# A change to a kernel

A Trainium2 kernel in raw Bass. Each change is traced through the code before it is run; then its result is given, and at the end why.

## The inputs

From the reference program:

~~~python
D_MODEL = 1024
BATCH = 1
SEQ = 256
DEPTH = 1
GRID_W = 64
CTX_LEN = 256
HEAD_DIM = 64
ROPE_THETA = 10000.0
NORM_EPS = 1e-6
Q_BLOCK = 128
DIFF_HEADS = 4
DIFF_V_DIM = 2 * HEAD_DIM
DIFF_WIDTH = DIFF_HEADS * DIFF_V_DIM
GQA_Q_HEADS = 8
GQA_KV_HEADS = 2
GQA_GROUP = GQA_Q_HEADS // GQA_KV_HEADS
GQA_WIDTH = GQA_Q_HEADS * HEAD_DIM
MIX_WIDTH = DIFF_WIDTH + GQA_WIDTH
GQA_KV_WIDTH = GQA_KV_HEADS * HEAD_DIM
IN_COLS = 3 * DIFF_WIDTH + GQA_WIDTH + 2 * GQA_KV_WIDTH
_IN_SPLITS = (DIFF_WIDTH, 2 * DIFF_WIDTH, 3 * DIFF_WIDTH,
              3 * DIFF_WIDTH + GQA_WIDTH, 3 * DIFF_WIDTH + GQA_WIDTH + GQA_KV_WIDTH)
PEER_HEADS = 8
PEER_N_KEYS = 128
PEER_N_EXPERTS = PEER_N_KEYS * PEER_N_KEYS
PEER_QUERY_DIM = 256
PEER_HALF = PEER_QUERY_DIM // 2
PEER_TOPK = 16
PEER_CHUNK = 128
CONV_WIDTH = 512
CONV_K = 31
HGRN_HEADS = 4
HGRN_DK = 128
HGRN_DV = 128
HGRN_KW = HGRN_HEADS * HGRN_DK
HGRN_VW = HGRN_HEADS * HGRN_DV
CHUNK = 64
MEM_LEN = 256
XA_HEADS = 4
TOP_K = 2
def setup_inputs(seed=0):
    out = dict(first_inputs(seed))
    for name, value in second_inputs(seed + 1).items():
        if name != "x":
            out[name + "_2"] = value
    return out
def setup_inputs(seed=0):
    import zlib
    import numpy as np
    out = dict(_drawn_inputs(seed))
    spreads = {}
    factors = {'norm1_g': 5.014,
     'norm2_g': 5.535,
     'diff_lq1': 8.0,
     'diff_subln_g': 2.946,
     'gqa_q_norm_g': 8.0,
     'gqa_k_norm_g': 8.0,
     'norm_mix_g_2': 3.256,
     'conv_ln_g_2': 25.837,
     'conv_ln_b_2': 28.834,
     'hgrn_onorm_g_2': 7.222,
     'norm_xa_g_2': 8.0,
     'norm_mem_g_2': 4.026,
     'router_group_b_2': 64.0,
     'router_expert_b_2': 29.304,
     'final_norm_g_2': 7.861,
     'diff_lq2': 2.9,
     'conv_b_2': 8.0,
     'norm_ffn_g_2': 8.0,
     'router_group_w_2': 2.99,
     'router_expert_w_2': 2.887,
     'moe_w_gate_2': 2.777}
    for name, (base, spread) in spreads.items():
        noise = np.random.default_rng([zlib.crc32(name.encode()), seed]).standard_normal(out[name].shape)
        drawn = base * np.exp(spread * noise) if base else spread * noise
        out[name] = jnp.asarray(drawn.astype(out[name].dtype))
    for name, factor in factors.items():
        out[name] = (out[name] * factor).astype(out[name].dtype)
    return out
~~~

## The kernel

This version passes the check below. Parts that the changes do not touch are left out, as marked.

~~~python
import math
from contextlib import ExitStack
import numpy as np
import concourse.bass as bass
from concourse import mybir
F32 = mybir.dt.float32
F32R = mybir.dt.float32r
U32 = mybir.dt.uint32
I32 = mybir.dt.int32
ALU = mybir.AluOpType
ACT = mybir.ActivationFunctionType
AX = mybir.AxisListType.X
P = 128
D = 1024
KT = D // P
T = 256
# ... lines 17 to 24 left out
CONV_K, CC = 31, 512
# ... lines 26 to 34 left out
LEVELS = 7
# ... lines 36 to 54 left out
    units = [("mod", n) for n in range(16)] + W_IN_UNITS + [("out", n) for n in range(8)]
    units += [("wq", n) for n in range(EARLY, 16)]
    return units + [("xk", n) for n in range(8)] + [("xv", n) for n in range(8)]
def plan_second():
    units = []
    for two in range(2):
# ... lines 61 to 68 stand in the diff
IN_SPLIT = [("dk", i) for i in range(4)] + [("gk", 0)] + [("gq", i) for i in range(4)] + [("dv", 0), ("dv", 2)]
HIGH_AT = ((0, 0), (0, 1), (1, 0), (1, 1), (0, 0), (0, 1), (1, 0), (1, 1), (0, 0), (1, None), (0, None))
HIGH_FREE = {4: ("dk", 0), 5: ("dk", 1), 6: ("dk", 2), 7: ("dk", 3), 8: ("gk", 0), 9: ("gq", 2), 10: ("gq", 3)}
LEAD_AT = {4: (4,), 5: (5,), 6: (6,), 7: (7,), 8: (8,), 11: (9,), 12: (10,)}
MOD_REST = 32
PIECES, SLOTS, PHASES = 6, 10, 5
SECOND_ACT = [u for u in SECOND if u[0] not in ("co", "ho", "mix", "xq", "xo")]
BETWEEN = SECOND[SECOND.index(("g", 0)):][:16]
SPLIT = BETWEEN + [(what, i) for what, a, b in (("co", 0, 4), ("ho", 0, 4), ("mix", 0, 8), ("xq", 0, 8), ("xo", 0, 8)) for i in range(a, b)]
PARTS_AT = (0, 0, 3, 3, 3, 3, 2, 2)
PARTS = [sum(PARTS_AT[:n]) for n in range(LEVELS + 2)]
# ... lines 80 to 84 left out
for _n, _w in (("ident", 128), ("iota", 128), ("ones", 128), ("before", 128), ("halves", 128), ("swap", 128),
# ... lines 86 to 91 left out
for _n, _w in (("b_mod", 48), ("norm1_g", 8), ("norm2_g", 8), ("final_norm_g", 8), ("norm_mix_g", 8),
               ("norm_xa_g", 8), ("norm_mem_g", 8), ("norm_ffn_g", 8), ("conv_b", 4), ("conv_ln_g", 4),
               ("conv_ln_b", 4), ("lb", 8), ("onorm_g", 1), ("subln_g", 1), ("gq_g", 1), ("gk_g", 1),
# ... lines 95 to 98 left out
FAMILIES = {
    "vector_marks": (("cs_zeroed", 1), ("eps_ready", 1), ("ones_ready", 1), ("sq1_summed", 2), ("picks_ready", 1), ("lprod_ready", 1), ("gs1_ready", 1), ("gk_normed", 1), ("rest_taken", 1), ("gq_normed", 2), ("mod_taken", 1), ("od_normed", 1), ("pair_ident_ready", 1), ("od1_normed", 1), ("memn_ready", 1), ("fg2_ready", 1), ("fg_mix_ready", 1), ("lbd_ready", 1), ("h3_lo_ready", 1), ("f_ready", 1), ("kk_ready", 1), ("conv_ready", 1), ("conv_centred", 1), ("conv_normed", 1), ("router_scaled", 1), ("bias5_ready", 1), ("logitT_ready", 1), ("chosen_ready", 1),),
    "scalar_marks": (("cs_ready", 1), ("mod_rows_taken", 4), ("lam_exp", 1), ("h3_hi_ready", 1), ("lb_ready", 1), ("logf_ready", 1), ("ms2_taken", 1), ("cross_ready", 1), ("exp5_ready", 1),),
    "tensor_marks": (("mod1_ready", 1), ("lam_sums", 1), ("cross_mm", 1), ("logits_mm", 1), ("logits_turned", 1), ("places_mm", 1),),
    "score_products_done": (("scores_ready", 32), ("xscores_ready", 4)),
    "value_products_done": (("pv_ready", 16), ("xpv_ready", 4)),
    "probabilities_ready": (("P_ready", 16), ("xP_ready", 4)),
    "maxima_ready": (("nmax_ready", 32), ("xmax_ready", 4)),
    "exponentials_ready": (("exp_ready", 32), ("xexp_ready", 4)),
    "squares_ready": (("sq1_ready", 2), ("sqg_ready", 5), ("sqo_ready", 1), ("sq2_ready", 8), ("sqo1_ready", 1), ("sq2b_ready", 1), ("sqm_ready", 1), ("sqx_ready", 8), ("sqh_ready", 2), ("sqc_ready", 1), ("sqn_ready", 8), ("part5_ready", 2), ("ss5_ready", 1)),
    "deviation_ready": (("std1_ready", 1), ("stdg_ready", 3), ("stdo_ready", 1), ("std2_ready", 1), ("stdo1_ready", 1), ("std2b_ready", 1), ("stdm_ready", 1), ("stdx_ready", 1), ("stdc_ready", 1), ("stdh_ready", 2), ("std2n_ready", 1), ("stdn_ready", 1), ("std5_ready", 2), ("part5_scaled", 2), ("std6_ready", 2)),
    "sums_ready": (("ss1_ready", 1), ("ssg_ready", 3), ("sso_ready", 1), ("ss2_ready", 1), ("sso1_ready", 1), ("ss2b_ready", 1), ("ssm_ready", 1), ("ssx_ready", 1), ("ms2_ready", 1), ("meanc_ready", 1), ("varc_ready", 1), ("ssh_ready", 2), ("ssn_ready", 1)),
    "h_ready": (("h_x_ready", 8), ("H3_ready", 8), ("xq_taken", 8), ("h_tok_ready", 3)),
    "x_ready": (("x1_ready", 16), ("x2_ready", 8), ("x2n_ready", 8), ("x3_ready", 8), ("x4_ready", 8), ("x5_ready", 4)),
    "high_parts_ready": (("cv_hi_ready", 1), ("och_hi_ready", 2), ("mix_hi_ready", 4), ("h4_hi_ready", 8), ("xo_hi_ready", 4)),
    "low_parts_ready": (("cv_lo_ready", 1), ("och_lo_ready", 2), ("mix_lo_ready", 4), ("h4_lo_ready", 8), ("xo_lo_ready", 4)),
    "vectors_in": (("mem_in", 16), ("masks_in", 16), ("final_in", 16)),
}
FAMILY, BASE = {}, {}
for _f, _stages in FAMILIES.items():
    _at = 0
# ... lines 120 to 122 left out
def base(name):
    return BASE[name]
def build(nc, t):
    ctx = ExitStack()
    with ctx:
# ... lines 128 to 133 left out
        def S(name):
            name = FAMILY.get(name, name)
            if name not in sems:
                sems[name] = ctx.enter_context(nc.semaphore(name))
            return sems[name]
        def three(ap, n):
            return ap.rearrange("p (a b) -> p a b", a=n)
# ... lines 141 to 147 left out
        X = sb("X", KT * T)
        H = sb("H", KT * T)
# ... lines 150 to 153 left out
        bank = [ctx.enter_context(nc.psum_tensor(f"bank{i}", [P, 512], F32)) for i in range(8)]
# ... lines 155 to 157 left out
        def v(name, i=0, n=1):
            a, _ = VEC[name]
            return vec[:, a + i:a + i + n]
        def area(start, cols):
            return big[:, start:start + cols]
        ident, ones, halves, swap = cst("ident"), cst("ones"), cst("halves"), cst("swap")
        Xv, Hv = three(X[:], KT), three(H[:], KT)
        mod3 = three(modT[:], 48)
        eps = small[:, 0:1]
# ... lines 167 to 237 left out
        rs2n = area(18048, 256)
        eps2 = small[:, 659:660]
        up = area(0, 4 * (CONV_K - 1 + T)).rearrange("p (c t) -> p c t", c=4)
        cv = area(1152, 1024).rearrange("p (c t) -> p c t", c=4)
# ... lines 242 to 246 left out
        gg = three(area(7296, 1024), 4)
# ... lines 248 to 256 left out
        cv_hi, och_hi, cv_lo, och_lo = (three(split_parts[:, 1024 * a:1024 * (a + 1)], 4) for a in range(4))
# ... lines 258 to 267 left out
        gcs, grs = three(work[:, 0:2048], KT), three(work[:, 2048:4096], KT)
# ... lines 269 to 271 left out
        sqc = three(area(8320, 1024), 4)
        sgate = cv
        mean, rstdc = area(9344, 256), area(9600, 256)
# ... lines 275 to 349 left out
        def second_done(eng, what, i):
            eng.wait_ge(S("second_unit_done"), SECOND.index((what, i)) + 1)
# ... lines 352 to 354 left out
        def second_bank(what, i):
            return bank[SECOND.index((what, i)) % 4]
# ... lines 357 to 503 left out
        def _(act):
            chain = [0]
            def link(ins):
                chain[0] += 1
                ins.then_inc(S("act_own"), 1)
                act.wait_ge(S("act_own"), chain[0])
# ... lines 510 to 512 left out
            def set_table(func):
                act.activation(table_spare, eps, func)
# ... lines 515 to 527 left out
            for k in range(KT):
                act.wait_ge(S("normed1"), k + 1)
                act.activation(hAll[:, k, 0:T], hAll[:, k, 0:T], ACT.Identity, scale=gs_c[:, k:k + 1],
                               bias=mod3[:, k, 1:2]).then_inc(S("h_ctx_ready"), 1)
# ... lines 532 to 549 left out
            for n, (what, i) in enumerate(W_IN_UNITS):
# ... lines 551 to 563 left out
                if n in (11, 14, 15):
                    j = (11, 14, 15).index(n)
                    act.wait_ge(S("ssg_ready"), base("ssg_ready") + j + 1)
                    act.activation((rsk, rsg[:, 0:512], rsg[:, 512:1024])[j], bank[6][:], ACT.Sqrt, scale=1.0 / HD,
                                   bias=eps).then_inc(S("stdg_ready"), 1)
# ... lines 569 to 574 left out
            def exps(i):
                slot = P_slot(i)
                for r in range(2):
# ... lines 578 to 581 left out
                    act.activation(Pb[:, slot, r, :], bank[score_bank(i, r)][:], ACT.Exp, scale=HD ** -0.5,
                                   bias=nmx[:, c:c + 1], accum_out=rsum[:, c:c + 1]).then_inc(S("exp_ready"), 1)
# ... lines 584 to 596 left out
            def root_od1():
                act.wait_ge(S("sso1_ready"), base("sso1_ready") + 1)
                act.activation(rs_od, bank[2][:], ACT.Sqrt, scale=1.0 / P, bias=eps).then_inc(S("stdo1_ready"), 1)
            def square_x1(ks):
                for k in ks:
                    act.wait_ge(S("x1_ready"), base("x1_ready") + k + 1)
                    act.activation(sq2[0][:, k, :], Xv[:, k, 0:P], ACT.Square).then_inc(S("sq2_ready"), 1)
            def square_x1_last():
                act.wait_ge(S("x1_ready"), base("x1_ready") + 16)
                act.activation(sq2[1], Xv[:, :, P:T], ACT.Square).then_inc(S("sq2b_ready"), 1)
            def root_x1(tt):
                name = ("ss2_ready", "ss2b_ready")[tt]
                act.wait_ge(S(name), base(name) + 1)
                act.activation(rs2, bank[7 - tt][:, 0:P], ACT.Sqrt, scale=1.0 / D, bias=eps).then_inc(
                    S(("std2_ready", "std2b_ready")[tt]), 1)
            def shift_h2(tt):
                for k in range(KT):
                    act.wait_ge(S("h2_scaled"), 8 * tt + k + 1)
                    h = Hv[:, k, tt * P:(tt + 1) * P]
                    act.activation(h, h, ACT.Identity, bias=mod3[:, 24 + k, 0:1]).then_inc(S("h2_ready"), 1)
            def take_query(m):
# ... lines 618 to 624 left out
                act.activation(qh[:, m % 2, of(tiles)], bank[4][:, of(tiles)], ACT.Copy).then_inc(S("qh_ready"), 1)
# ... lines 626 to 635 left out
            def take_x_pairs(tt, bs):
                for b in bs:
                    act.wait_ge(S("x_pairs_turned"), 4 * tt + b + 1)
                    act.activation(x_pairs[tt][:, b // 2, (b % 2) * 512:(b % 2 + 1) * 512], bank[2 * tt + b % 2][:], ACT.Copy).then_inc(S("x_pairs_ready"), 1)
            def take_gate(s):
                act.wait_ge(S("gate_turned"), s + 1)
                a = PTOP * (s % 2)
                act.activation(gate_r[:, a:a + PTOP].rearrange("p (j g) -> p g j", g=2),
                               bank[7][:, 32:48].rearrange("p (g j) -> p g j", g=2), ACT.Copy).then_inc(S("gate_taken"), 1)
# ... lines 645 to 656 left out
            def weigh(b):
# ... lines 658 to 665 left out
                act.activation(diag[:, b % DIAGS, :], pair_ident, ACT.Copy, scale=weights[:, c]).then_inc(S("diag_ready"), 1)
            def take_y(tt, halves):
# ... lines 668 to 671 left out
                for half in halves:
                    act.activation(y_rows[tt][:, half * 512:(half + 1) * 512], bank[2 * tt + half][:], ACT.Copy).then_inc(S("y_rows_ready"), 1)
# ... lines 674 to 704 left out
            for b in range(BLOCKS):
# ... lines 706 to 735 left out
                if s == 6:
                    if c == 5:
                        act.wait_ge(S("mem_in"), base("mem_in") + 16)
                        act.activation(sqm, memn, ACT.Square).then_inc(S("sqm_ready"), 1)
                    if c == 11:
                        act.wait_ge(S("ssm_ready"), base("ssm_ready") + 1)
                        act.activation(rsm, bank[5][:, 0:T], ACT.Sqrt, scale=1.0 / D, bias=eps).then_inc(S("stdm_ready"), 1)
# ... lines 743 to 747 left out
                if (s, c) == (PH + 1, 0):
                    act.wait_ge(S("x2_first_ready"), KT)
                    act.activation(sqx0, Xv[:, :, 0:P], ACT.Square).then_inc(S("sqx_first_ready"), 1)
                if (s, c) == (PH + 1, 6):
                    act.wait_ge(S("ssx_first_ready"), 1)
                    act.activation(rs2n[:, 0:P], bank[6][:, P:T], ACT.Copy)
                    act.activation(rsx[:, 0:P], bank[6][:, 0:P], ACT.Sqrt, scale=1.0 / D, bias=eps2).then_inc(S("stdx_first_ready"), 1)
# ... lines 755 to 757 left out
            for k in range(KT):
                act.wait_ge(S("x2_ready"), base("x2_ready") + k + 1)
                act.activation(sqx1[:, k, :], Xv[:, k, P:T], ACT.Square).then_inc(S("sqx_ready"), 1)
            act.wait_ge(S("ssx_ready"), base("ssx_ready") + 1)
            act.activation(rsx[:, P:T], bank[1][:, 0:P], ACT.Sqrt, scale=1.0 / D, bias=eps2).then_inc(S("stdx_ready"), 1)
# ... lines 763 to 767 left out
            def take2(units):
                for what, i in units:
                    second_done(act, what, i)
                    src = second_bank(what, i)[:, 0:T]
                    out, func = out2[what](i)
                    act.activation(out, three(src, TT) if what == "i" else src, func).then_inc(S("taken2"), 1)
            act.wait_ge(S("H3_ready"), base("H3_ready") + KT)
            act.activation(h_hi, Hv, ACT.Copy).then_inc(S("h3_hi_ready"), 1)
            def lead2(m):
                n = SECOND.index(SPLIT[m])
                pair_landed(act, PAIRS1 + n // 2)
                if m >= 2:
                    second_done(act, *SPLIT[m - 2])
                act.activation(w_hi[m % 2], second_unit(n), ACT.Copy).then_inc(S("w2_hi_ready"), 1)
# ... lines 782 to 785 left out
            take2([("f", i) for i in range(4)])
            act.wait_ge(S("f_ready"), base("f_ready") + 1)
            act.activation(DE, ff.rearrange("p c t -> p (c t)"), ACT.Ln).then_inc(S("logf_ready"), 1)
            take2([("ca", 2), ("cg", 2)])
            act.wait_ge(S("dist_ready"), 1)
            act.activation(DE, DE, ACT.Exp).then_inc(S("decay_ready"), 1)
            take2([("ca", 3), ("cg", 3)])
            take2([("q", i) for i in range(4)])
            for lev in range(LEVELS + 2):
                if 1 <= lev <= LEVELS:
                    act.wait_ge(S("dist_ready"), lev + 1)
                    act.activation(DE, DE, ACT.Exp).then_inc(S("decay_ready"), 1)
                if lev == 0:
                    lead2(0)
                    lead2(1)
                    act.wait_ge(S("ms2_ready"), base("ms2_ready") + 1)
# ... lines 802 to 841 stand in the diff
                act.activation(mix_hi[:, 2 * i:2 * i + 2, :], gcs[:, 2 * i:2 * i + 2, :], ACT.Copy).then_inc(S("mix_hi_ready"), 1)
            for k in range(KT):
                if k < KT - 1:
                    lead2(26 + k)
                act.wait_ge(S("x3_ready"), base("x3_ready") + k + 1)
                act.activation(sqn[:, k, :], Xv[:, k, :], ACT.Square).then_inc(S("sqn_ready"), 1)
                act.activation(h_hi[:, k, :], Xv[:, k, :], ACT.Copy, scale=v("norm_xa_g", k)).then_inc(S("h4_hi_ready"), 1)
                if k == KT - 1:
                    lead2(33)
            act.wait_ge(S("ssn_ready"), base("ssn_ready") + 1)
            act.activation(rsn, bank[6][:, 0:T], ACT.Sqrt, scale=1.0 / D, bias=eps).then_inc(S("stdn_ready"), 1)
            def x_exp(h):
                act.wait_ge(S("xmax_ready"), base("xmax_ready") + h + 1)
                for qt in range(TT):
                    c = 2 * h + qt
                    ins = act.activation(xP[:, h, qt, :], bank[4 + h % 2][:, qt * T:(qt + 1) * T], ACT.Exp, scale=1.0 / 16.0,
                                         bias=xnmx[:, c:c + 1], accum_out=xrs[:, c:c + 1])
                ins.then_inc(S("xexp_ready"), 1)
            def take_xPT(h):
                act.wait_ge(S("xPT_mm"), h + 1)
                act.activation(xPT[:, h, :, :].rearrange("p k q -> p (k q)"), bank[6 + h % 2][:], ACT.Copy).then_inc(S("xPT_ready"), 1)
# ... lines 863 to 866 left out
            def take_values(h):
                act.wait_ge(S("xpv_ready"), base("xpv_ready") + h + 1)
                act.activation(h_hi[:, 2 * h:2 * h + 2, :], three(second_bank("xq", 4 + h)[:], 2), ACT.Copy).then_inc(S("xo_hi_ready"), 1)
# ... lines 870 to 886 left out
            def take_turned(half, sums):
                act.wait_ge(S("x_turned"), half + 1)
                for tt in range(TT):
                    act.activation(junk5[:, 2 * half + tt, :], x_turned[2 * tt + half], ACT.Square, accum_out=sums[:, tt:tt + 1]).then_inc(S("ss5_tok"), 1)
            def copy_turned(half):
                if half == 1:
                    act.wait_ge(S("h_tok_ready"), base("h_tok_ready") + 2)
                for tt in range(TT):
                    act.activation(x_tok[:, tt, half * 512:(half + 1) * 512], x_turned[2 * tt + half], ACT.Copy).then_inc(S("x_tok_ready"), 1)
# ... lines 896 to 900 left out
            for tt in range(TT):
                act.wait_ge(S("ss5_tok"), 3 + tt)
                act.activation(ss5[:, tt:tt + 1], second5[:, tt:tt + 1], ACT.Sqrt, scale=1.0 / D, bias=bias5[:, tt:tt + 1]).then_inc(S("std5_ready"), 1)
# ... lines 904 to 910 left out
            def silu_of(q):
                act.wait_ge(S("gate_mm"), q + 1)
                nc.scalar.activation(silu, bank[4][:], ACT.Silu).then_inc(S("silu_ready"), 1)
            def take_gathered(q):
                for b in range(2):
                    act.wait_ge(S(("gather_half", "gather_mm")[b]), q + 1)
                    nc.scalar.activation(hg[:, 4 * b:4 * b + 4, :].rearrange("p k n -> p (k n)"), bank[6 + b][:], ACT.Copy).then_inc(
                        S(("hg_half", "hg_ready")[b]), 1)
            def take_y(q):
                act.wait_ge(S("down_mm"), q + 1)
                act.wait_ge(S("selT_ready"), q + 1)
                for b in range(2):
                    nc.scalar.activation(y_hi[:, 512 * b:512 * (b + 1)], bank[6 + b][:], ACT.Copy, scale=w_slot).then_inc(S("y_hi_ready"), 1)
# ... lines 924 to 932 left out
            for tt in range(TT):
                act.wait_ge(S("x5_ready"), base("x5_ready") + tt + 1)
                act.activation(hg_spent[:, tt * 512:(tt + 1) * 512], x5[:, tt, 0:512], ACT.Square, accum_out=fin_part[:, tt:tt + 1]).then_inc(S("part5_ready"), 1)
                act.wait_ge(S("part5_ready"), base("part5_ready") + tt + 1)
                act.activation(fin_part[:, tt:tt + 1], fin_part[:, tt:tt + 1], ACT.Identity, scale=1.0 / D, bias=eps).then_inc(S("part5_scaled"), 1)
            for tt in range(TT):
                if tt == 0:
                    act.wait_ge(S("ss5_first"), 1)
                else:
                    act.wait_ge(S("x5_ready"), base("x5_ready") + tt + 3)
                    act.activation(hg_spent[:, tt * 512:(tt + 1) * 512], x5[:, tt, 512:1024], ACT.Square, accum_out=ss5[:, tt:tt + 1]).then_inc(S("ss5_ready"), 1)
                    act.wait_ge(S("ss5_ready"), base("ss5_ready") + 1)
                act.wait_ge(S("part5_scaled"), base("part5_scaled") + tt + 1)
                act.activation(ss5[:, tt:tt + 1], ss5[:, tt:tt + 1], ACT.Sqrt, scale=1.0 / D, bias=fin_part[:, tt:tt + 1]).then_inc(S("std6_ready"), 1)
        @block.tensor
        def _(pe):
# ... lines 949 to 1284 left out
            def turn_last_y():
                pe.wait_ge(S("y_rows_ready"), 3)
                for n in range(8):
# ... lines 1288 to 1290 left out
                    nc.tensor.transpose(bank[4 + n // 2][:, a:a + P], y_rows[1][:, n * P:(n + 1) * P], ident).then_inc(S("y_turned"), 1)
# ... lines 1292 to 1368 left out
            for k in range(KT):
                pe.wait_ge(S("sqx_ready"), base("sqx_ready") + k + 1)
# ... lines 1371 to 1373 left out
            def take2(what, i):
                n = at2[0]
                assert SECOND[n] == (what, i)
                at2[0] += 1
                if n % 2 == 0:
                    pair_landed(pe, PAIRS1 + n // 2)
                if n >= 4:
                    prior = SECOND[n - 4]
                    if prior in SECOND_ACT:
                        pe.wait_ge(S("taken2"), SECOND_ACT.index(prior) + 1)
                    elif prior[0] in ("co", "ho"):
                        pe.wait_ge(S("merge_taken"), prior[1] + (1 if prior[0] == "co" else 5))
                    elif prior[0] == "xq":
                        pe.wait_ge(S("xq_taken"), base("xq_taken") + prior[1] + 1)
                    elif prior[0] == "mix":
                        pe.wait_ge(S("x3_ready"), base("x3_ready") + prior[1] + 1)
                    else:
                        pe.wait_ge(S("x4_ready"), base("x4_ready") + prior[1] + 1)
                return second_unit(n)
            def project_parts(ms):
                for m in ms:
                    take2(*BETWEEN[m])
                    hi, out = three(w_hi[m % 2], KT), second_bank(*BETWEEN[m])[:, 0:T]
                    lo = three(second_unit(SECOND.index(BETWEEN[m]), ring_parts), KT)
                    pe.wait_ge(S("w2_hi_ready"), m + 1)
                    for k in range(KT):
                        nc.tensor.matmul(out, hi[:, k, :], h_hi[:, k, :], start=(k == 0), stop=False)
                        nc.tensor.matmul(out, hi[:, k, :], h_lo[:, k, :], start=False, stop=False)
                    pe.wait_ge(S("w2_lo_ready"), m + 1)
                    for k in range(KT):
                        last = nc.tensor.matmul(out, lo[:, k, :], h_hi[:, k, :], start=False, stop=(k == KT - 1))
                    last.then_inc(S("second_unit_done"), 1)
# ... lines 1406 to 1445 left out
            def project(units, rhs, ready=None):
                for what, i in units:
                    w, b = three(take2(what, i), KT), second_bank(what, i)
                    if what == "i":
                        for tt in range(TT):
                            for k in range(KT):
                                last = nc.tensor.matmul(b[:, tt * P:(tt + 1) * P], rhs[:, k, tt * P:(tt + 1) * P], w[:, k, :],
                                                        start=(k == 0), stop=(k == KT - 1))
                    else:
                        for k in range(KT):
                            if ready and (what, i) == units[0]:
                                pe.wait_ge(S(ready), base(ready) + k + 1)
                            last = nc.tensor.matmul(b[:, 0:T], w[:, k, :], rhs[:, k, :], start=(k == 0), stop=(k == KT - 1))
                    last.then_inc(S("second_unit_done"), 1)
# ... lines 1460 to 1471 left out
            for lev in range(LEVELS + 2):
                if lev <= LEVELS:
                    pe.wait_ge(S("qke_ready"), lev + 1)
                if lev == LEVELS:
# ... lines 1476 to 1478 left out
                else:
                    n_level = min(lev, LEVELS)
                    if n_level >= 1:
                        pe.wait_ge(S("level_taken"), n_level)
                    for h in range(4):
                        for tt in range(TT):
                            i = 2 * h + tt
                            a, b = (ke[:, h, tt, :], qe[:, h, tt, :]) if lev < LEVELS else \
                                (kk[:, h, tt * P:(tt + 1) * P], qq[:, h, tt * P:(tt + 1) * P])
                            last = nc.tensor.matmul(bank[4 + i // 4][:, (i % 4) * P:(i % 4 + 1) * P], a, b, start=True, stop=True)
                    last.then_inc(S("level_mm"), 1)
                if lev < 2:
# ... lines 1491 to 1498 stand in the diff
                o_ = bank[6 + h // 2][:, (h % 2) * T:(h % 2 + 1) * T]
                v0, v1 = vi[:, 0, h * P:(h + 1) * P], vi[:, 1, h * P:(h + 1) * P]
                nc.tensor.matmul(o_[:, 0:P], v0, scT[:, h, 0, :], start=True, stop=True)
                nc.tensor.matmul(o_[:, P:T], v0, cross[:, h, :], start=True, stop=False)
# ... lines 1503 to 1524 stand in the diff
                pe.wait_ge(S("sqn_ready"), base("sqn_ready") + k + 1)
                last = nc.tensor.matmul(bank[6][:, 0:T], ones, sqn[:, k, :], start=(k == 0), stop=(k == KT - 1))
                if k == KT - 1:
                    last.then_inc(S("ssn_ready"), 1)
            for i in range(8):
                if i == 0:
                    project_split_late("mix", 0, mix_hi, mix_lo,
                                       ((range(0, 6), ("mix_hi_ready", 3), ("mix_lo_ready", 3), None),
                                        (range(6, KT), ("mix_hi_ready", 4), ("mix_lo_ready", 4), None)))
                else:
                    project_split([("mix", i)], mix_hi, mix_lo, ("mix_hi_ready", base("mix_hi_ready") + 4),
# ... lines 1536 to 1561 left out
                        last = nc.tensor.matmul(second_bank("xq", 4 + h)[:, d * T:(d + 1) * T], xv[:, kt, (2 * h + d) * P:(2 * h + d + 1) * P],
                                                xPT[:, h, kt, :], start=(kt == 0), stop=(kt == 1))
# ... lines 1564 to 1632 left out
            nc.tensor.matmul(bank[4][:, 64:96], ones, chosen[:, 1, :], start=False, stop=True).then_inc(S("places_mm"), 1)
# ... lines 1634 to 1730 left out
        def _(dve):
            chain = [0]
            def link(ins):
                chain[0] += 1
                ins.then_inc(S("dve_own"), 1)
                dve.wait_ge(S("dve_own"), chain[0])
# ... lines 1737 to 1957 left out
            def mem_norm(ks):
                if ks[0] == 0:
                    dve.wait_ge(S("stdm_ready"), base("stdm_ready") + 1)
# ... lines 1961 to 1989 left out
            dve.tensor_tensor(pair_ident, ident[:, 0:HALF], ident[:, HALF:P], ALU.add).then_inc(S("pair_ident_ready"), 1)
# ... lines 1991 to 1999 left out
            for b in range(BLOCKS):
# ... lines 2001 to 2020 left out
                if (s, c) == (PH, 10):
                    link(dve.tensor_tensor(gain2, v("final_norm_g", 0, 8), v("final_norm_g", 0, 8), ALU.mult))
# ... lines 2023 to 2025 left out
                    dve.tensor_tensor(fg_mix, v("final_norm_g", 0, 8), v("norm_mix_g", 0, 8), ALU.mult).then_inc(S("fg_mix_ready"), 1)
# ... lines 2027 to 2054 left out
            dve.wait_ge(S("stdx_ready"), base("stdx_ready") + 1)
# ... lines 2056 to 2058 left out
            for k in range(KT):
                dve.scalar_tensor_tensor(Hv[:, k, P:T], Xv[:, k, P:T], fg_mix[:, k:k + 1], rsx[:, P:T], ALU.mult, ALU.mult).then_inc(S("H3_ready"), 1)
            dve.tensor_tensor(lbd, v("lb", 0, 4), v("lb", 4, 4), ALU.subtract).then_inc(S("lbd_ready"), 1)
# ... lines 2062 to 2067 left out
            dve.tensor_tensor(h_lo, Hv, h_hi, ALU.subtract).then_inc(S("h3_lo_ready"), 1)
# ... lines 2069 to 2094 left out
            def rest2(m):
                n = SECOND.index(SPLIT[m])
                dve.wait_ge(S("w2_hi_ready"), m + 1)
                dve.tensor_tensor(second_unit(n, ring_parts), second_unit(n), w_hi[m % 2], ALU.subtract).then_inc(S("w2_lo_ready"), 1)
            def take_level(n, mask):
                dve.wait_ge(S("level_mm"), n + 1)
                for b in range(2):
                    ins = dve.copy_predicated(sc8[:, 4 * b:4 * b + 4, :], wide(mask, 4).bitcast(U32), three(bank[4 + b][:], 4))
                ins.then_inc(S("level_taken"), 1)
            for lev in range(LEVELS + 1):
# ... lines 2105 to 2110 left out
                if lev >= 1:
                    dve.wait_ge(S("qke_ready"), lev)
# ... lines 2113 to 2125 left out
                else:
                    late = range(PARTS[lev - 1] + 1, PARTS[lev])
                    for m in late[:1]:
                        rest2(m)
                    take_level(lev - 1, masks[:, lev - 1, :])
                    for m in late[1:]:
                        rest2(m)
                dve.wait_ge(S("decay_ready"), lev + 1)
                dve.tensor_tensor(K0, k0, D0, ALU.mult)
                dve.tensor_tensor(Q1, q1, D1, ALU.mult).then_inc(S("qke_ready"), 1)
# ... lines 2136 to 2181 stand in the diff
                dve.wait_ge(S("merge_taken"), 5 + i)
                dve.tensor_tensor(gcs[:, 2 * i:2 * i + 2, :], gcs[:, 2 * i:2 * i + 2, :], grs[:, 2 * i:2 * i + 2, :], ALU.add).then_inc(S("merged"), 1)
                rest2(22 + i)
                if i >= 1:
                    mix_rest(i - 1)
            mix_rest(3)
            dve.wait_ge(S("x2n_ready"), base("x2n_ready") + KT)
            dve.wait_ge(S("router_in"), 32)
            dve.tensor_tensor(r_w, r_w, each(v("norm_ffn_g", 0, 8), 36), ALU.mult).then_inc(S("router_scaled"), 1)
            for i in range(8):
                second_done(dve, "mix", i)
                dve.tensor_tensor(Xv[:, i, :], second_bank("mix", i)[:, 0:T], Xv[:, i, :], ALU.add).then_inc(S("x3_ready"), 1)
                dve.wait_ge(S("h4_hi_ready"), base("h4_hi_ready") + i + 1)
                dve.wait_ge(S("x3_ready"), base("x3_ready") + i + 1)
                dve.scalar_tensor_tensor(h_lo[:, i, :], Xv[:, i, :], v("norm_xa_g", i), h_hi[:, i, :], ALU.mult, ALU.subtract).then_inc(S("h4_lo_ready"), 1)
                if i < 7:
                    rest2(26 + i)
            dve.wait_ge(S("stdn_ready"), base("stdn_ready") + 1)
            link(dve.reciprocal(rsn, rsn))
            rest2(33)
            def take_queries(*which):
                for i in which:
                    second_done(dve, "xq", i)
                    dve.tensor_tensor(xaq[:, i, :], second_bank("xq", i)[:, 0:T], rsn, ALU.mult).then_inc(S("xq_taken"), 1)
# ... lines 2206 to 2216 left out
            def values_rest(h):
                dve.wait_ge(S("xo_hi_ready"), base("xo_hi_ready") + h + 1)
                dve.tensor_tensor(h_lo[:, 2 * h:2 * h + 2, :], three(second_bank("xq", 4 + h)[:], 2), h_hi[:, 2 * h:2 * h + 2, :],
                                  ALU.subtract).then_inc(S("xo_lo_ready"), 1)
# ... lines 2221 to 2236 left out
            for i in range(8):
                second_done(dve, "xo", i)
                dve.tensor_tensor(Xv[:, i, :], second_bank("xo", i)[:, 0:T], Xv[:, i, :], ALU.add).then_inc(S("x4_ready"), 1)
# ... lines 2240 to 2251 left out
                if i == 6:
                    dve.wait_ge(S("ss5_tok"), 2)
                    dve.tensor_scalar(bias5, first5, 1.0 / D, EPS, ALU.mult, ALU.add).then_inc(S("bias5_ready"), 1)
# ... lines 2255 to 2258 left out
            dve.wait_ge(S("std5_ready"), base("std5_ready") + 2)
# ... lines 2260 to 2289 left out
            dve.tensor_tensor(e21.unsqueeze(2), em8[:, :, 1:2], em8[:, :, 0:1], ALU.subtract).then_inc(S("shifted5"), 1)
# ... lines 2291 to 2336 left out
            def middle(q, p, moved=None):
# ... lines 2338 to 2351 left out
                for b in range(2):
                    c = slice(512 * b, 512 * (b + 1))
                    dve.wait_ge(S("y_hi_ready"), q * 2 + b + 1)
                    nc.vector.scalar_tensor_tensor(y_lo[:, c], bank[6 + b][:], w_slot, y_hi[:, c], ALU.mult, ALU.subtract).then_inc(S("y_lo_ready"), 1)
# ... lines 2356 to 2371 left out
            for tt in range(TT):
                dve.wait_ge(S("std6_ready"), base("std6_ready") + tt + 1)
# ... lines 2374 to 2427 left out
    second["co"], second["ho"] = tiles(g["conv_w_out_2"][0], 256), tiles(g["hgrn_w_out_2"][0], 256)
# ... lines 2429 to 2455 left out
    for lev in range(LEVELS):
# ... lines 2457 to 2476 left out
~~~

## The check

Each version is built for the chip and then run in the instruction-level simulator with its race detector on. The run must end, and the outputs must be finite and agree with the reference within bounds. A version can fail by a data race, a semaphore race, a deadlock, NaN or inf, wrong values, a read of memory that it has not written, or a refusal by the build. The simulator fills memory that was never written with NaN and refuses most reads of bytes that still belong to an earlier tile.

## Change 1, to the kernel above

~~~diff
--- before.py
+++ after.py
@@ -61,8 +61,8 @@
         units += [(what, 2 * two + i) for i in range(2) for what in ("ca", "cg")]
         if two == 0:
             units += [("f", i) for i in range(4)]
-    for what, a, b in (("q", 0, 4), ("i", 0, 4), ("g", 0, 4), ("gc", 0, 8), ("gr", 0, 8),
-                       ("co", 0, 4), ("ho", 0, 4), ("mix", 0, 8), ("xq", 0, 8), ("xo", 0, 8)):
+    for what, a, b in (("q", 0, 4), ("i", 0, 4), ("g", 0, 4), ("gc", 0, 8), ("gr", 0, 6),
+                       ("co", 0, 4), ("gr", 6, 8), ("ho", 0, 4), ("mix", 0, 8), ("xq", 0, 8), ("xo", 0, 8)):
         units += [(what, i) for i in range(a, b)]
     return units
 FIRST, SECOND = plan_first(), plan_second()
@@ -802,40 +802,48 @@
                     act.activation(rs2n[:, P:T], bank[6][:, 0:P], ACT.Copy).then_inc(S("ms2_taken"), 1)
                 if lev in (1, 2):
                     take2([("i", 2 * lev - 2), ("i", 2 * lev - 1)])
-                if lev >= 1:
+                if 1 <= lev <= LEVELS:
                     for m in range(PARTS[lev - 1], PARTS[lev]):
                         take2(BETWEEN[m:m + 1])
                         lead2(m + 2)
+            act.wait_ge(S("ms2_taken"), base("ms2_taken") + 1)
+            act.activation(rs2n, rs2n, ACT.Sqrt, scale=1.0 / D, bias=eps).then_inc(S("std2n_ready"), 1)
+            take2(BETWEEN[14:15])
+            lead2(16)
             act.wait_ge(S("cross_mm"), base("cross_mm") + 1)
             act.activation(cross, three(bank[7][:], 4), ACT.Copy).then_inc(S("cross_ready"), 1)
+            take2(BETWEEN[15:16])
+            lead2(17)
+            act.wait_ge(S("conv_centred"), base("conv_centred") + 1)
+            act.activation(sqc, cv, ACT.Square).then_inc(S("sqc_ready"), 1)
+            act.wait_ge(S("varc_ready"), base("varc_ready") + 1)
+            act.activation(rstdc, bank[6][:, T:2 * T], ACT.Sqrt, scale=1.0 / CC, bias=eps).then_inc(S("stdc_ready"), 1)
+            set_table(ACT.Silu)
+            act.wait_ge(S("conv_normed"), base("conv_normed") + 1)
+            for i in range(4):
+                act.activation(cv[:, i, :], cv[:, i, :], ACT.Silu, scale=v("conv_ln_g", i), bias=v("conv_ln_b", i)).then_inc(S("conv_act"), 1)
+            act.wait_ge(S("conv_act"), 4)
+            act.activation(cv_hi, cv, ACT.Copy).then_inc(S("cv_hi_ready"), 1)
             for n in range(2):
                 act.wait_ge(S("rec_ready"), n + 1)
                 o_ = och[:, 2 * n:2 * n + 2, :].rearrange("p h t -> p (h t)")
                 act.activation(o_, bank[6 + n][:], ACT.Copy)
                 act.activation(sqh[:, 2 * n:2 * n + 2, :].rearrange("p h t -> p (h t)"), bank[6 + n][:], ACT.Square).then_inc(S("sqh_ready"), 1)
-            act.wait_ge(S("conv_centred"), base("conv_centred") + 1)
-            act.activation(sqc, cv, ACT.Square).then_inc(S("sqc_ready"), 1)
-            take2([("gr", 4)])
-            act.wait_ge(S("varc_ready"), base("varc_ready") + 1)
-            act.activation(rstdc, bank[5][:, 0:T], ACT.Sqrt, scale=1.0 / CC, bias=eps).then_inc(S("stdc_ready"), 1)
             for n in range(2):
                 act.wait_ge(S("ssh_ready"), base("ssh_ready") + n + 1)
                 act.activation(rsh[:, n * 512:(n + 1) * 512], bank[6 + n][:], ACT.Sqrt, scale=1.0 / P, bias=eps).then_inc(S("stdh_ready"), 1)
-            act.wait_ge(S("ms2_taken"), base("ms2_taken") + 1)
-            act.activation(rs2n, rs2n, ACT.Sqrt, scale=1.0 / D, bias=eps).then_inc(S("std2n_ready"), 1)
-            take2([("gr", 5)])
-            act.wait_ge(S("conv_normed"), base("conv_normed") + 1)
-            for i in range(4):
-                act.activation(cv[:, i, :], cv[:, i, :], ACT.Silu, scale=v("conv_ln_g", i), bias=v("conv_ln_b", i)).then_inc(S("conv_act"), 1)
-            act.wait_ge(S("conv_act"), 4)
-            act.activation(cv_hi, cv, ACT.Copy).then_inc(S("cv_hi_ready"), 1)
-            take2([("gr", i) for i in (6, 7)])
-            for n in range(2):
+            take2([("gr", 4), ("gr", 5)])
+            def high_rows(n):
                 act.wait_ge(S("och_normed"), 2 * n + 2)
                 act.activation(och_hi[:, 2 * n:2 * n + 2, :], och[:, 2 * n:2 * n + 2, :], ACT.Copy).then_inc(S("och_hi_ready"), 1)
+            lead2(18)
+            lead2(19)
+            high_rows(0)
+            lead2(20)
+            lead2(21)
+            high_rows(1)
+            take2([("gr", 6), ("gr", 7)])
             set_table(ACT.Sqrt)
-            for m in range(18, 22):
-                lead2(m)
             for i in range(4):
                 lead2(22 + i)
                 act.wait_ge(S("merged"), i + 1)
@@ -1491,8 +1499,21 @@
                     project([("i", 2 * lev), ("i", 2 * lev + 1)], Hv)
                 if lev == 2:
                     pe.wait_ge(S("h3_lo_ready"), base("h3_lo_ready") + 1)
-                if lev <= LEVELS:
+                if lev < LEVELS:
                     project_parts(range(PARTS[lev], PARTS[lev + 1]))
+                elif lev == LEVELS:
+                    project_parts([14])
+                    pe.wait_ge(S("conv_ready"), base("conv_ready") + 1)
+                    for i in range(4):
+                        last = nc.tensor.matmul(bank[6][:, 0:T], ones, cv[:, i, :], start=(i == 0), stop=(i == 3))
+                    last.then_inc(S("meanc_ready"), 1)
+                    project_parts([15])
+            pe.wait_ge(S("sqc_ready"), base("sqc_ready") + 1)
+            for i in range(4):
+                last = nc.tensor.matmul(bank[6][:, T:2 * T], ones, sqc[:, i, :], start=(i == 0), stop=(i == 3))
+            last.then_inc(S("varc_ready"), 1)
+            project([("gr", 4)], Hv)
+            pe.wait_ge(S("stdc_ready"), base("stdc_ready") + 1)
             pe.wait_ge(S("cross_ready"), base("cross_ready") + 1)
             pe.wait_ge(S("level_taken"), LEVELS + 1)
             for h in range(4):
@@ -1503,22 +1524,14 @@
                 last = nc.tensor.matmul(o_[:, P:T], v1, scT[:, h, 1, :], start=False, stop=True)
                 if h % 2 == 1:
                     last.then_inc(S("rec_ready"), 1)
-            pe.wait_ge(S("conv_ready"), base("conv_ready") + 1)
-            for i in range(4):
-                last = nc.tensor.matmul(bank[4][:, 0:T], ones, cv[:, i, :], start=(i == 0), stop=(i == 3))
-            last.then_inc(S("meanc_ready"), 1)
-            project([("gr", 4)], Hv)
-            pe.wait_ge(S("sqc_ready"), base("sqc_ready") + 1)
-            for i in range(4):
-                last = nc.tensor.matmul(bank[5][:, 0:T], ones, sqc[:, i, :], start=(i == 0), stop=(i == 3))
-            last.then_inc(S("varc_ready"), 1)
+            project([("gr", 5)], Hv)
             for n in range(2):
                 pe.wait_ge(S("sqh_ready"), base("sqh_ready") + n + 1)
                 nc.tensor.matmul(bank[6 + n][:], ones, sqh[:, 2 * n:2 * n + 2, :].rearrange("p h t -> p (h t)"),
                                  start=True, stop=True).then_inc(S("ssh_ready"), 1)
-            project([("gr", i) for i in range(5, 8)], Hv)
             project_split([("co", i) for i in range(4)], cv_hi, cv_lo,
                           ("cv_hi_ready", base("cv_hi_ready") + 1), ("cv_lo_ready", base("cv_lo_ready") + 1))
+            project([("gr", 6), ("gr", 7)], Hv)
             project_split([("ho", i) for i in range(4)], och_hi, och_lo,
                           ("och_hi_ready", base("och_hi_ready") + 2), ("och_lo_ready", base("och_lo_ready") + 2))
             def sum_x3(k):
@@ -2136,46 +2149,53 @@
                 for m in range(PARTS[lev], PARTS[lev + 1])[:1]:
                     rest2(m)
                 some_taps(TAPS_AT[lev])
-            for m in range(PARTS[LEVELS] + 1, PARTS[LEVELS + 1]):
-                rest2(m)
-            take_level(LEVELS, ident)
             dve.wait_ge(S("taps"), 4 * CONV_K)
             dve.tensor_copy(mean[:, 0:1], cv[:, 0, 0:1]).then_inc(S("conv_ready"), 1)
+            rest2(15)
+            dve.wait_ge(S("std2n_ready"), base("std2n_ready") + 1)
+            link(dve.reciprocal(rs2n, rs2n))
             dve.wait_ge(S("meanc_ready"), base("meanc_ready") + 1)
-            link(dve.tensor_scalar(mean, bank[4][:, 0:T], 1.0 / CC, None, ALU.mult))
+            link(dve.tensor_scalar(mean, bank[6][:, 0:T], 1.0 / CC, None, ALU.mult))
             dve.tensor_tensor(cv, cv, wide(mean, 4), ALU.subtract).then_inc(S("conv_centred"), 1)
+            for k in range(KT):
+                dve.scalar_tensor_tensor(Xv[:, k, :], Xv[:, k, :], v("final_norm_g", k), rs2n, ALU.mult, ALU.mult).then_inc(S("x2n_ready"), 1)
+            take_level(LEVELS, ident)
             rest2(16)
-            rest2(17)
             dve.wait_ge(S("stdc_ready"), base("stdc_ready") + 1)
             link(dve.reciprocal(rstdc, rstdc))
             dve.wait_ge(S("conv_centred"), base("conv_centred") + 1)
             dve.tensor_tensor(cv, cv, wide(rstdc, 4), ALU.mult).then_inc(S("conv_normed"), 1)
-            for n in range(2):
+            rest2(17)
+            dve.wait_ge(S("cv_hi_ready"), base("cv_hi_ready") + 1)
+            dve.tensor_tensor(cv_lo, cv, cv_hi, ALU.subtract).then_inc(S("cv_lo_ready"), 1)
+            def merge_conv(i):
+                second_done(dve, "co", i)
+                dve.tensor_tensor(gcs[:, 2 * i:2 * i + 2, :], gcs[:, 2 * i:2 * i + 2, :], three(second_bank("co", i)[:], 2), ALU.mult).then_inc(S("merge_taken"), 1)
+            def norm_rows(n, between):
                 dve.wait_ge(S("stdh_ready"), base("stdh_ready") + n + 1)
                 link(dve.reciprocal(rsh[:, n * 512:(n + 1) * 512], rsh[:, n * 512:(n + 1) * 512]))
+                rest2(between)
                 o_ = och[:, 2 * n:2 * n + 2, :]
                 link(dve.scalar_tensor_tensor(o_, o_, v("onorm_g"), three(rsh[:, n * 512:(n + 1) * 512], 2), ALU.mult, ALU.mult))
-                ins = dve.tensor_tensor(o_, o_, gg[:, 2 * n:2 * n + 2, :], ALU.mult)
-                ins.then_inc(S("och_normed"), 2)
-                if n == 0:
-                    dve.wait_ge(S("cv_hi_ready"), base("cv_hi_ready") + 1)
-                    dve.tensor_tensor(cv_lo, cv, cv_hi, ALU.subtract).then_inc(S("cv_lo_ready"), 1)
-            for n in range(2):
+                dve.tensor_tensor(o_, o_, gg[:, 2 * n:2 * n + 2, :], ALU.mult).then_inc(S("och_normed"), 2)
+            def low_rows(n):
                 dve.wait_ge(S("och_hi_ready"), base("och_hi_ready") + n + 1)
                 dve.tensor_tensor(och_lo[:, 2 * n:2 * n + 2, :], och[:, 2 * n:2 * n + 2, :], och_hi[:, 2 * n:2 * n + 2, :],
                                   ALU.subtract).then_inc(S("och_lo_ready"), 1)
-            dve.wait_ge(S("std2n_ready"), base("std2n_ready") + 1)
-            link(dve.reciprocal(rs2n, rs2n))
+            norm_rows(0, 18)
+            merge_conv(0)
+            norm_rows(1, 19)
+            merge_conv(1)
+            low_rows(0)
+            rest2(20)
+            low_rows(1)
+            merge_conv(2)
+            merge_conv(3)
+            rest2(21)
             def mix_rest(i):
                 dve.wait_ge(S("mix_hi_ready"), base("mix_hi_ready") + i + 1)
                 dve.tensor_tensor(mix_lo[:, 2 * i:2 * i + 2, :], gcs[:, 2 * i:2 * i + 2, :], mix_hi[:, 2 * i:2 * i + 2, :],
                                   ALU.subtract).then_inc(S("mix_lo_ready"), 1)
-            for i in range(4):
-                second_done(dve, "co", i)
-                dve.tensor_tensor(gcs[:, 2 * i:2 * i + 2, :], gcs[:, 2 * i:2 * i + 2, :], three(second_bank("co", i)[:], 2), ALU.mult).then_inc(S("merge_taken"), 1)
-                rest2(18 + i)
-                for k in (2 * i, 2 * i + 1):
-                    dve.scalar_tensor_tensor(Xv[:, k, :], Xv[:, k, :], v("final_norm_g", k), rs2n, ALU.mult, ALU.mult).then_inc(S("x2n_ready"), 1)
             for i in range(4):
                 second_done(dve, "ho", i)
                 dve.tensor_tensor(grs[:, 2 * i:2 * i + 2, :], grs[:, 2 * i:2 * i + 2, :], three(second_bank("ho", i)[:], 2), ALU.mult).then_inc(S("merge_taken"), 1)
~~~

### Trace

1. The diff in order.
- plan: `("gr", 0, 6)`, `("co", 0, 4)`, `("gr", 6, 8)`, then `ho`; this shifts indices in `SECOND`, banks (index % 4) and ring units.
- ScalarE: parts stop at lev 7. The root of `rs2n`, the square `sqc`, the root of `rstdc` (from `bank[6][:, T:2 * T]`), the Silu and `cv_hi` move before the `rec_ready` copies; `lead2(18..21)` and `high_rows` are interleaved.
- TensorE, loop: part 14, mean sum into `bank[6][:, 0:T]`, part 15; afterwards the variance sum into `bank[6][:, T:2 * T]`, `gr` 4, a wait on `stdc_ready`.
- TensorE, later: old sums in banks 4 and 5 removed; `gr` 5 before the `sqh` sums, `gr` 6 and 7 after `co`.
- VectorE: `conv_ready`, `rest2(15)`, `std2n` wait, mean, `x2n`, `take_level`, and then interleaved `norm_rows`, `merge_conv`, `low_rows`.
- `FAMILIES` has no hunk.

2. Plan indices. Two rounds of `ca`/`cg` and one of `f` make 12 units; `q` 12–15, `i` 16–19, `g` 20–23, `gc` 24–31, `gr` 0–5 at 32–37, `co` 38–41, `gr` 6, 7 at 42, 43, `ho` 44–47. `BETWEEN` still holds `g` 0 to `gr` 3, 16 units. TensorE issues parts 14, 15 (units 34, 35), `gr` 4, `gr` 5, `co`, `gr` 6, 7, `ho`: the same order, so `assert SECOND[n] == (what, i)` holds.

3. Bank reuse. Is a `co` bank overwritten early? `gr` 6 is unit 42, bank 2, prior unit 38 = `co` 0; it waits `merge_taken` 1, which `merge_conv(0)` supplies. `ho` 0 (44) waits for `co` 2, count 3. `ho` 2 (46) has prior `gr` 6 and waits on `taken2`; `ho` 3 waits for `gr` 7. The last of these also orders the write of `grs` tiles 6 and 7 before VectorE multiplies them after `second_done(dve, "ho", 3)`. That closes.

4. Parts. `PARTS` is 0,0,0,3,6,9,12,14,16. At lev 7 ScalarE takes parts 12 and 13 and leads 14 and 15; VectorE runs `rest2(14)` in its loop and `rest2(15)` after `conv_ready`. TensorE part 14 therefore has both its weights, and part 15 needs no value from TensorE beyond part 13. No cycle arises here.

5. Bank 6. Its earlier reader is the `ms2_taken` copy at lev 0 on ScalarE. TensorE's mean sum comes after part 14, which waits for `w2_hi_ready` 15, issued by a later ScalarE instruction; the Trainium skill describes ScalarE's queue as strict FIFO. The variance sum starts a new group in the same bank, which clears the `has_written` bits but not data, as the skill's PSUM page says; the mean columns have also been read before `conv_centred`. Operands are fp32 from PSUM into VectorE and ScalarE, one PSUM input each, which is legal.

6. Semaphore identities. `S(name)` begins with `name = FAMILY.get(name, name)`, so every stage in one family shares one semaphore, and `base(name)` offsets it. The listing in `deviation_ready` reads `("stdc_ready", 1), ("stdh_ready", 2), ("std2n_ready", 1)`. The lines that fill `BASE` are partly left out, but `_at = 0` per family and the use `base(...) + 1` fix a running sum in listed order. Let B be `base("stdc_ready")`. Then `stdc` waits for B+1, `stdh` for B+2 and B+3, `std2n` for B+4. The earlier stages sum to 1+3+1+1+1+1+1+1 = 10 through `stdx_ready`, so B = 10 and the values are 11, 12, 13 and 14.

7. Does the old issue order match? The old lines on ScalarE ran `stdc_ready`, two `stdh_ready`, then `std2n_ready`: counts 11, 12, 13, 14. The listing suits it.

8. New issue order on ScalarE: right after the loop, `act.activation(rs2n, rs2n, ACT.Sqrt, ...)` increments `std2n_ready`, raising the shared semaphore from 10 to 11. `stdc_ready` and `stdh_ready` follow much later. VectorE, after `rest2(15)`, executes `dve.wait_ge(S("std2n_ready"), base("std2n_ready") + 1)`, that is, at least 14. Can it reach 14 without VectorE? Three more increments are needed: one `stdc`, two `stdh`.

9. Follow the first of them. `stdc_ready` comes after ScalarE's wait for `varc_ready`, and before that its wait for `conv_centred`. `conv_centred` is incremented by `dve.tensor_tensor(cv, cv, wide(mean, 4), ALU.subtract)`, which stands behind the `std2n` wait on VectorE. So VectorE waits at 14 with the value at 11, ScalarE waits for `conv_centred`, and TensorE, after part 15 and the last level products, waits for `sqc_ready`, which ScalarE has not issued. No other printed instruction increments these three stages. The cycle closes.

10. A second place: `squares_ready` lists `("sqh_ready", 2), ("sqc_ready", 1)`, whereas the new ScalarE order issues `sqc` before both `sqh`. TensorE's `sqc` wait is at base(`sqh`)+3, while its `sqh` producers need `rec_ready`, which TensorE issues only after that wait. That would lock as well even if step 9 did not. Likewise TensorE's new wait for `stdc_ready` at 11 could be met by the `std2n` increment, but TensorE does not get that far.

11. Remaining families. `sums_ready` has `ms2`, `meanc`, `varc`, `ssh`: new order agrees. `vector_marks` has `conv_ready`, `conv_centred`, `conv_normed`: agrees. `high_parts_ready` has `cv_hi` then `och_hi`: agrees. `scalar_marks` has `ms2_taken`, `cross_ready`: agrees. Whether `sqc` and `mean` now overlap live level buffers depends on left-out layout lines; this is undecided.

12. Weighing: the shared-count mismatch in step 9 is certain on every schedule, with `squares_ready` a second independent lock. The stale-count semaphore hazard and the undecided aliasing are only possible and rank behind it. The forecast is that VectorE stalls at the `std2n` wait with ScalarE and TensorE behind it.

Verdict before the run: it deadlocks (chance of passing: 3 in 100).

### Result

The version deadlocked.

~~~text
DeadlockException: Deadlock detected!
simulate(): machine quiescent with 34 timeline(s) still parked — deadlock:
  core 0 I-13139: parked on SemWait { wait: SyncWait { sync_type: semaphore, id: 159, ant_name: Some("deviation_ready"), wait_mode: sem_ge_imm, wait_value: Some(14), wait_reg: None }, receive_overhead_ns: 7 }
  core 0 I-13712: parked on SemWait { wait: SyncWait { sync_type: semaphore, id: 96, ant_name: Some("barrier_Pool_Activation_PE_DVE_SP_gather"), wait_mode: sem_ge_imm, wait_value: Some(4), wait_reg: None }, receive_overhead_ns: 8 }
  core 0 I-195: parked on SemWait { wait: SyncWait { sync_type: semaphore, id: 121, ant_name: Some("second_unit_done"), wait_mode: sem_ge_imm, wait_value: Some(38), wait_reg: None }, receive_overhead_ns: 0 }
  core 0 I-4559: parked on SemWait { wait: SyncWait { sync_type: semaphore, id: 156, ant_name: Some("vector_marks"), wait_mode: sem_ge_imm, wait_value: Some(25), wait_reg: None }, receive_overhead_ns: 8 }
[cut]
~~~

## Trying a fix

Step 9 found this: deviation_ready is parked at 14, the std2n_ready count, and vector_marks at 25, which sums to conv_centred. The family must list std2n_ready before stdc_ready and stdh_ready. Step 10's sqc_ready and sqh_ready need the same swap. The message is cut afterwards.

~~~diff
--- before.py
+++ after.py
@@ -106,6 +106,6 @@
     "maxima_ready": (("nmax_ready", 32), ("xmax_ready", 4)),
     "exponentials_ready": (("exp_ready", 32), ("xexp_ready", 4)),
-    "squares_ready": (("sq1_ready", 2), ("sqg_ready", 5), ("sqo_ready", 1), ("sq2_ready", 8), ("sqo1_ready", 1), ("sq2b_ready", 1), ("sqm_ready", 1), ("sqx_ready", 8), ("sqh_ready", 2), ("sqc_ready", 1), ("sqn_ready", 8), ("part5_ready", 2), ("ss5_ready", 1)),
-    "deviation_ready": (("std1_ready", 1), ("stdg_ready", 3), ("stdo_ready", 1), ("std2_ready", 1), ("stdo1_ready", 1), ("std2b_ready", 1), ("stdm_ready", 1), ("stdx_ready", 1), ("stdc_ready", 1), ("stdh_ready", 2), ("std2n_ready", 1), ("stdn_ready", 1), ("std5_ready", 2), ("part5_scaled", 2), ("std6_ready", 2)),
+    "squares_ready": (("sq1_ready", 2), ("sqg_ready", 5), ("sqo_ready", 1), ("sq2_ready", 8), ("sqo1_ready", 1), ("sq2b_ready", 1), ("sqm_ready", 1), ("sqx_ready", 8), ("sqc_ready", 1), ("sqh_ready", 2), ("sqn_ready", 8), ("part5_ready", 2), ("ss5_ready", 1)),
+    "deviation_ready": (("std1_ready", 1), ("stdg_ready", 3), ("stdo_ready", 1), ("std2_ready", 1), ("stdo1_ready", 1), ("std2b_ready", 1), ("stdm_ready", 1), ("stdx_ready", 1), ("std2n_ready", 1), ("stdc_ready", 1), ("stdh_ready", 2), ("stdn_ready", 1), ("std5_ready", 2), ("part5_scaled", 2), ("std6_ready", 2)),
     "sums_ready": (("ss1_ready", 1), ("ssg_ready", 3), ("sso_ready", 1), ("ss2_ready", 1), ("sso1_ready", 1), ("ss2b_ready", 1), ("ssm_ready", 1), ("ssx_ready", 1), ("ms2_ready", 1), ("meanc_ready", 1), ("varc_ready", 1), ("ssh_ready", 2), ("ssn_ready", 1)),
     "h_ready": (("h_x_ready", 8), ("H3_ready", 8), ("xq_taken", 8), ("h_tok_ready", 3)),
~~~

The waits become 11 for std2n_ready, 12 for stdc_ready and 13 and 14 for stdh_ready, which is the order in which ScalarE issues them; sqc_ready likewise precedes both sqh_ready counts. Later bases keep their values. The remaining risk is that mean, sqc, cv_hi or cv_lo, now written earlier, share bytes with level or score buffers whose layout is left out. No further cycle shows in the printed order, so a pass is more likely than not. Chance of passing: 77 in 100.

The patched version passed the check.

The run confirms that the two reordered listings together let the changed order finish and agree with the reference; the patched version was not run on a chip. The patch cures the fault and gives up no overlap and no part of the change. The `squares_ready` swap was not tested alone, so its separate need rests on the code. No other printed family needs mending, and the feared byte overlap raised no failure.

## Why change 1 failed

A stage's targets are a range of its family's shared semaphore, placed by the listed order, so that order must be the order in which the increments come. The rule comes from the code: `FAMILY.get(name, name)` and `base(name)`. Before the change ScalarE issued the stages of both families as listed. A chip would be harmed too: the Trainium skill's page on debugging hangs names unsatisfiable semaphore waits as a cause.

The trace in hindsight. The forecast of a deadlock was right. Steps 6 to 9 decided it, and they hold. The lock of step 10 in `squares_ready` recounts to a target of 30 against a count of 28; it did not decide the failing run, because ScalarE never issued `sqc`, and the patched version no longer has it. The early release of TensorE's `stdc_ready` wait, also in step 10, goes with the new listing. The overlap left open in step 11 rests on left-out layout lines; the patched version passed with the moved writes in place, so the check found no fault there.

To carry over. Where several stages share one semaphore and take their targets from a listed order, a change that moves increments between stages needs each moved stage recounted against that list, along with who must run before the missing increments.
